# A change to a kernel

A Trainium2 kernel in raw Bass. Each change is traced through the code before it is run; then its result is given, and at the end why.

## The inputs

From the reference program:

~~~python
D_MODEL = 1024
BATCH = 1
SEQ = 256
DEPTH = 1
NORM_EPS = 1e-6
N_BRANCHES = 4
BRANCH_WIDTH = 512
D_FF = 4 * D_MODEL
Q_BLOCK = 128
DN_HEADS = 4
DN_HEAD_DIM = 128
DN_CONV = 4
DN_CHUNK = 64
MLA_HEADS = 4
MLA_Q_RANK = 256
MLA_KV_RANK = 128
MLA_NOPE = 128
MLA_ROPE = 64
MLA_V = 128
MLA_QK_DIM = MLA_NOPE + MLA_ROPE
ROPE_THETA = 10000.0
SG_GROUPS = 4
SG_GROUP_DIM = 128
SG_CHUNK = 128
FOX_HEADS = 4
FOX_HEAD_DIM = 128
IN_SPLITS = (
    3 * DN_HEADS * DN_HEAD_DIM,
    DN_HEADS * DN_HEAD_DIM,
    DN_HEADS,
    DN_HEADS,
    MLA_Q_RANK,
    MLA_KV_RANK,
    MLA_ROPE,
    SG_GROUPS * SG_GROUP_DIM,
    SG_GROUPS * SG_GROUP_DIM,
    3 * FOX_HEADS * FOX_HEAD_DIM,
    FOX_HEADS,
    N_BRANCHES * D_MODEL,
)
D_IN = sum(IN_SPLITS)
DEPTH_2 = 2
PLE_DIM = 256
N_EVEN = (DEPTH_2 + 1) // 2
N_ODD = DEPTH_2 // 2
SSD_HEADS = 16
SSD_HEAD_DIM = 64
SSD_INNER = SSD_HEADS * SSD_HEAD_DIM
SSD_GROUPS = 2
SSD_HPG = SSD_HEADS // SSD_GROUPS
SSD_STATE = 128
def setup_inputs(seed=0):
    out = dict(first_inputs(seed))
    for name, value in second_inputs(seed + 1).items():
        if name != "x":
            out[name + "_2"] = value
    return out
def setup_inputs(seed=0):
    import zlib
    import numpy as np
    out = dict(_drawn_inputs(seed))
    spreads = {}
    factors = {'mla_q_norm_g': 5.233,
     'mla_kv_norm_g': 3.37,
     'mla_qk_q_g': 5.053,
     'mla_qk_k_g': 5.242,
     'fox_q_norm_g': 4.035,
     'fox_k_norm_g': 4.323,
     'ssd_conv_b_2': 8.0,
     'ssd_d_2': 47.886,
     'ssd_norm_w_2': 200.0,
     'b_qkv_2': 8.0,
     'attn_sinks_2': 8.0,
     'b_o_2': 5.099,
     'b_ple_gate_2': 8.0,
     'dn_a_log': 32.6,
     'sg_v_norm_g': 3.476,
     'dn_dt_bias': 8.0,
     'dn_out_norm_g': 3.189}
    for name, (base, spread) in spreads.items():
        noise = np.random.default_rng([zlib.crc32(name.encode()), seed]).standard_normal(out[name].shape)
        drawn = base * np.exp(spread * noise) if base else spread * noise
        out[name] = jnp.asarray(drawn.astype(out[name].dtype))
    for name, factor in factors.items():
        out[name] = (out[name] * factor).astype(out[name].dtype)
    return out
~~~

## The kernel

This version passes the check below. Parts that the changes do not touch are left out, as marked.

~~~python
from contextlib import ExitStack
import numpy as np
import concourse.bass as bass
from concourse import mybir
F32 = mybir.dt.float32
F32R = mybir.dt.float32r
I32 = mybir.dt.int32
ACT = mybir.ActivationFunctionType
ALU = mybir.AluOpType
AX_X = mybir.AxisListType.X
P = 128
TOK = 256
NT = TOK // P
D = 1024
KD = D // P
# ... lines 16 to 19 left out
W = 512
# ... lines 21 to 23 left out
IN_SIZES = (3 * W, W, DN_H, DN_H, MLA_QR, MLA_KVR, ROPE, W, W, 3 * W, DN_H, 4 * D)
# ... lines 25 to 29 left out
DFF2 = ((8 * D + 3 * 256 - 1) // (3 * 256)) * 256
KF2 = DFF2 // P
PLE = 256
AH, AKV, AD = 16, 4, 64
M_XBC, M_DT, M_B = D, D + XBC, D + XBC + SSD_H
M_C, M_H = M_B + D, M_B + 2 * D
ALPHA = 4 ** 0.25
ZA, ZB = 336, 344
UK = 2
RAW = 5
# ... lines 40 to 47 stand in the diff
    if width == SSD_H + ZA:
        return (c0, SSD_H), (0, ZA)
    return ((c0, width),)
def gemm_plan():
    g = []
    for j, n in enumerate(("dq", "dk", "dv")):
        g.append((n, "w_in", KD, O_DN + j * W, W, "F"))
    g.append(("abc", "w_in", KD, O_A, ABC + DN_H, "T"))
    g.append(("z", "w_in", KD, O_Z, W, "T"))
    for j, n in enumerate(("fq", "fk", "fv")):
        g.append((n, "w_in", KD, O_FOX + j * W, W, "T"))
    g.append(("sv", "w_in", KD, O_SV, W, "T"))
    g.append(("su", "w_in", KD, O_SU, W, "F"))
    def gates(i):
        for c in range(2):
            g.append((f"gate{i}_{c}", "w_in", KD, O_GATE + i * D + c * W, W, "T"))
    def branch(i):
        for c in range(2):
            g.append((f"br{i}_{c}", f"w_branch{i}", 4, c * W, W, "T"))
    gates(0)
    branch(0)
    for j in range(2):
        g.append((f"uq{j}", "mla_w_uq", 2, j * 2 * QK, 2 * QK, "T"))
    for j in range(2):
        g.append((f"ukv{j}", "mla_w_ukv", 1, j * W, W, "T"))
# ... lines 73 to 75 left out
    for c in range(2):
        g.append((f"wo{c}", "w_out", KD, c * W, W, "T"))
    for c in range(DFF // W):
        g.append((f"f1_{c}", "w_ff1", KD, c * W, W, "F"))
    for c in range(2):
        g.append((f"f2_{c}", "w_ff2", DFF // P, c * W, W, "T"))
    for c in range(3):
        if c == 2:
            g.append(("dt", "w_in_mix", KD, M_DT, SSD_H + ZA, "T"))
        g.append((f"xbc{c}", "w_in_mix", KD, M_XBC + c * W, W, "F"))
    for c in range(2):
        g.append((f"mz{c}", "w_in_mix", KD, ZA + c * ZB, ZB, "T"))
    for c in range(2):
        for n, o in (("sc", M_C), ("sh", M_H), ("sb", M_B)):
            g.append((f"{n}{c}", "w_in_mix", KD, o + c * W, W, "F"))
    for part, k0 in (("a", KD), ("b", 0)):
        for c in range(2):
# ... lines 93 to 100 stand in the diff
                for c in range(2):
                    g.append((f"ao{c}{part}", "w_o", kt, c * W, W, "T", k0))
        for c in range(2):
            g.append((f"pw{i}_{c}", f"w_ple{i}", 2, c * W, W, "T"))
        for c in range(-(-DFF2 // W)):
            w = min(W, DFF2 - c * W)
            g.append((f"fg{i}_{c}", f"w_gate{i}", KD, c * W, w, "F"))
            g.append((f"fu{i}_{c}", f"w_up{i}", KD, c * W, w, "F"))
        for c in range(2):
            g.append((f"fd{i}_{c}", f"w_down{i}", KF2, c * W, W, "T"))
        for c in range(2):
            g.append((f"pg{i}_{c}", f"w_pgate{i}", KD, c * W, W, "T"))
    chunks, units, left = {}, [], [0, 0]
    for n, (name, w, kt, c0, width, mode, *k0) in enumerate(g):
        first, k0 = len(units), k0[0] if k0 else 0
        for k in range(0, kt, UK):
            units.append((w, k0 + k, min(UK, kt - k), c0, width))
        if name not in PARTIAL:
# ... lines 119 to 121 left out
TURNS = (("x1", KD), ("oa", 4), ("cqkv", 3), ("merged", KD), ("x2", KD), ("x3", KD), ("p0", 2), ("y", KD),
         ("x4", KD), ("x5", KD), ("x6", KD), ("p1", 2), ("x7", KD), ("x8", KD))
HALVES = 4
def turn_plan():
    plan, at = {}, 0
# ... lines 127 to 132 left out
def const_table():
    i = np.arange(P)
    same = (i[:, None] // 64) == (i[None, :] // 64)
    parts = {
# ... lines 137 to 140 left out
        "ident": np.eye(P),
# ... lines 142 to 156 left out
    at, cols = 0, []
# ... lines 158 to 161 left out
    return np.ascontiguousarray(np.concatenate(cols, axis=1))
# ... lines 163 to 170 left out
    out, at = {}, 0
# ... lines 172 to 175 left out
def build(nc, a, out):
    chunks, units = gemm_plan()
    turns = turn_plan()
# ... lines 179 to 183 left out
    with ctx:
# ... lines 185 to 191 left out
        X = sb("X", [P, NT, D])
        XThi = sb("XThi", [P, KD, TOK], F32R)
        XTlo = sb("XTlo", [P, KD, TOK], F32R)
# ... lines 195 to 201 left out
        rs = sb("rs", [P, 16])
# ... lines 203 to 213 left out
        ident = con("ident")
# ... lines 215 to 227 left out
        attn_sum2 = sb("attn_sum2", [P, 2, 4, 2])
# ... lines 229 to 292 left out
        PThi = sb("PThi", [P, 2, TOK], F32R)
        PTlo = sb("PTlo", [P, 2, TOK], F32R)
# ... lines 295 to 300 left out
        moments = sb("moments", [P, NT, 2])
# ... lines 302 to 307 left out
        lnr = sb("lnr", [P, 5, D])
        pin = sb("pin", [P, NT, PLE])
# ... lines 310 to 339 left out
        bo = sb("bo", [P, D], where=m5)
# ... lines 341 to 358 left out
        pm = ctx.enter_context(nc.psum_tensor("pm", [P, 4, BANK], F32))
# ... lines 360 to 367 left out
        S = {n: sem(n) for n in names}
# ... lines 369 to 378 left out
        def begun(name, n):
            return chunks[name][1] + n
# ... lines 381 to 412 left out
        def _(sp_):
            sp_.dma_start(X[:, 0, :], a["x"][0:P, :]).then_inc(S["x_in"], 16)
            sp_.dma_start(X[:, 1, :], a["x"][P:2 * P, :]).then_inc(S["x1_in"], 16)
# ... lines 416 to 427 left out
            sp_.dma_start(rows_out[:, :, 0:W], X[:, :, 0:W]).then_inc(S["out_done"], 16)
            for t in range(NT):
                sp_.wait_ge(S["x_end"], 4 + t)
                sp_.dma_start(rows_out[:, t, W:D], X[:, t, W:D]).then_inc(S["out_done"], 16)
            sp_.wait_ge(S["out_done"], 48)
        @block.gpsimd
        def _(pool):
            for u, (w, k, nk, c0, width) in enumerate(units):
                pool.wait_ge(S["w_hi"], u + 1)
                nc.gpsimd.tensor_tensor(wlo[:, u % SPLIT, 0:nk, 0:width], raw[:, u % RAW, 0:nk, 0:width],
                                        whi[:, u % SPLIT, 0:nk, 0:width].bitcast(F32),
                                        ALU.subtract).then_inc(S["w_lo"], 1)
        @block.scalar
        def _(act):
            seq = [0]
            def link(ins):
                seq[0] += 1
                ins.then_inc(S["act_seq"], 1)
                act.wait_ge(S["act_seq"], seq[0])
# ... lines 447 to 451 left out
            def high_halves(until):
                while split[0] < min(until, len(units)):
                    u = split[0]
                    w, k, nk, c0, width = units[u]
                    act.wait_ge(s_raw[u % RAW], 16 * arrived[u])
                    if u >= SPLIT:
                        act.wait_ge(S["w_used"], u - SPLIT + 1)
                    fn(whi[:, u % SPLIT, 0:nk, 0:width], raw[:, u % RAW, 0:nk, 0:width],
                       ACT.Copy).then_inc(S["w_hi"], 1)
                    split[0] += 1
            def ready(name):
                high_halves(landed(name) + AHEAD)
                act.wait_ge(S["w_used"], landed(name))
# ... lines 465 to 468 left out
            def turn(name, hi, gain=None, first=0, stop=None):
                g0, n, nf = turns[name]
                for g in range(first, n if stop is None else stop):
                    k = min(2, nf - 2 * g)
                    act.wait_ge(S["t_pe"], g0 + g + 1)
                    bank = pm[:, (g0 + g) % 4, 0:k * TOK].rearrange("p (f t) -> p f t", t=TOK)
                    if gain is None:
                        fn(hi[:, 2 * g:2 * g + k, :], bank, ACT.Copy).then_inc(S["t_hi"], 1)
                    else:
                        for f in range(k):
                            last = fn(hi[:, 2 * g + f, :], bank[:, f, :], ACT.Copy, scale=gain(2 * g + f))
                        last.then_inc(S["t_hi"], 1)
            def turn_tile(name, hi, t):
                g0 = turns[name][0]
                for h in range(2):
                    g = g0 + 2 * t + h
                    act.wait_ge(S["t_pe"], g + 1)
                    bank = pm[:, g % 4, :].rearrange("p (f t) -> p f t", t=P)
                    fn(hi[:, 4 * h:4 * h + 4, t * P:(t + 1) * P], bank, ACT.Copy).then_inc(S["t_hi"], 1)
# ... lines 488 to 502 left out
            rstd(rs[:, 0:NT], ss[:, 0:NT], D, eps6).then_inc(S["rstd"], 1)
            act.wait_ge(S["cols"], 1)
            fn(colA[:], pm[:, 0, 0:n_a], ACT.Copy)
            fn(colB[:], pm[:, 0, P:P + n_b], ACT.Copy).then_inc(S["cols"], 1)
            act.wait_ge(S["cols"], 2)
# ... lines 508 to 555 left out
            for s in range(6):
                for hf in range(2):
                    act.wait_ge(S["dn_t1"], 2 * s + hf + 1)
                    cols = slice(hf * TOK, (hf + 1) * TOK)
                    fn((d_t1 if s else d_x)[:, cols], pm[:, 2 * hf, 0:TOK], ACT.Copy).then_inc(S["dn_t1c"], 1)
# ... lines 561 to 563 left out
            fn(merged[:], fx[:, :, 0:D], ACT.Square).then_inc(S["f_sq"], 1)
# ... lines 565 to 600 left out
            rstd(rs[:, 0:8], ss[:, 0:8], DH, eps6).then_inc(S["dn_orn"], 1)
# ... lines 602 to 609 left out
            act.wait_ge(S["t_lo"], turns["oa"][0] + turns["oa"][1])
# ... lines 611 to 633 left out
            for i in range(2):
                act.wait_ge(S["m_ss"], i + 1)
                rstd(rs[:, 8 * i:8 * i + 8], ss[:, 8 * i:8 * i + 8], QK, eps6).then_inc(S["m_rn"], 1)
# ... lines 637 to 706 left out
            rstd(rs[:, 0:NT], ss[:, 0:NT], D, eps6).then_inc(S["rstd"], 1)
# ... lines 708 to 721 left out
            act.dma_start(pin[:], a["p0"].rearrange("(t p) d -> p t d", p=P)).then_inc(S["p_in"], 16)
# ... lines 723 to 729 left out
            turn("p0", PThi)
# ... lines 731 to 737 left out
            high_halves(begun("xbc2", 2) + AHEAD)
# ... lines 739 to 744 left out
            high_halves(begun("mz1", 1) + AHEAD)
# ... lines 746 to 749 left out
            high_halves(begun("mz1", 3) + AHEAD)
            act.wait_ge(S["s_st"], 1)
            fn(hst[:], pm[:, 2:4, :].rearrange("p a b -> p (a b)"), ACT.Copy).then_inc(S["s_stc"], 1)
            def squares(b):
                act.wait_ge(S["b_yd"], b + 1)
                t, cols = b // 2, slice((b % 2) * W, (b % 2 + 1) * W)
                return fn((xe, hst)[t][:, cols], yd[:, t, cols], ACT.Square, accum_out=ss[:, b:b + 1])
            for hb in range(8):
# ... lines 758 to 760 left out
                if hb == 1:
                    leave("mz1", zz[:, :, ZA + ZB:D], ACT.Silu)
                    logs()
                if hb in (1, 4, 7):
                    high_halves(begun("sc0", (1, 4, 7).index(hb)) + AHEAD)
# ... lines 766 to 769 left out
            rstd(rs[:, 0:4], ss[:, 0:4], W, eps5).then_inc(S["y_ss"], 1)
# ... lines 771 to 774 left out
                fn(BYhi[:, 8 + 4 * c:12 + 4 * c, :], accF(f"sb{c}"), ACT.Copy).then_inc(S["c_hi"], 1)
            high_halves(landed("mo1a") + AHEAD)
            turn("y", BYhi[:, 0:8, :], lambda f: bcol("ssd_norm_w", f))
            def load_rows(i):
                for j, n in enumerate(("ln_mix_g", "ln_mix_b", "ln_ffn_g", "ln_ffn_b", "b_ple_gate")):
# ... lines 780 to 785 stand in the diff
                rstd(rs[:, t:t + 1], moments[:, t, 1:2], 1, eps5).then_inc(S["ln_rs"], 1)
            def feed_forward(i):
                mixed = landed(("mo1b", "ao1c")[i])
                high_halves(mixed - (APART, 2)[i] + SPLIT)
                logs()
# ... lines 791 to 793 left out
                turn_tile(("x4", "x7")[i], XThi, 0)
                leave(f"pw{i}_0", pwt[:, 0])
                turn_tile(("x4", "x7")[i], XThi, 1)
                leave(f"pw{i}_1", pwt[:, 1])
                for c in range(-(-DFF2 // W)):
                    k = 6 * i + c
                    nf = chunks[f"fg{i}_{c}"][4] // P
                    if k:
                        act.wait_ge(S["h_x"], k)
                    leave(f"fg{i}_{c}", sg[:, 0:nf, :], ACT.Silu)
# ... lines 804 to 806 left out
                high_halves(landed(f"fd{i}_0") + AHEAD)
                down = landed(f"fd{i}_1")
                high_halves(down - APART + SPLIT)
# ... lines 810 to 812 left out
                turn_tile(("x5", "x8")[i], XThi, 0)
                layer_norm(2 * i + 1, 1)
                turn_tile(("x5", "x8")[i], XThi, 1)
                def sigmoid(part, view):
                    act.wait_ge(S["g_x"], 2 * i + part + 1)
                    fn(view, view, ACT.Sigmoid).then_inc(S["g_s"], 1)
                high_halves(landed(f"pg{i}_0") + AHEAD)
                sigmoid(0, accT(f"pg{i}_0"))
                if i == 0:
                    high_halves(landed("pg0_1") - 1 + AHEAD)
                    turn("x6", XThi, stop=2)
                    high_halves(landed("pg0_1") + AHEAD)
                    sigmoid(1, accT("pg0_1"))
                else:
                    for t in range(NT):
                        sigmoid(1 + t, accT("pg1_1")[:, t])
            feed_forward(0)
            logs()
# ... lines 831 to 838 stand in the diff
                for f in range(4):
                    last = fn(aqT[:, 4 * c + f, :], accF(f"aq{c}")[:, f, :], ACT.Identity,
# ... lines 841 to 846 stand in the diff
            last.then_inc(evac_at("ak")[0], 1)
            act.wait_ge(*evac_at("ak"))
            for kv in range(AKV):
# ... lines 850 to 856 stand in the diff
                act.wait_ge(S["a_s"], st + 5)
                for j in range(2):
                    sc = scores(st)[:, j]
                    fn(sc[:, 0:P], sc[:, 0:P], ACT.Exp, bias=neg[:, j, 0:1], accum_out=total[:, j, 0:1])
                    fn(sc[:, P:3 * P], sc[:, P:3 * P], ACT.Exp, bias=neg[:, j, 1:2], accum_out=total[:, j, 1:2])
# ... lines 862 to 883 left out
        def _(v):
            seq = [0]
            V = nc.vector
            def link(ins):
                seq[0] += 1
                ins.then_inc(S["dve_seq"], 1)
                v.wait_ge(S["dve_seq"], seq[0])
            def turn(name, hi, lo, gain=None, first=0, stop=None):
                g0, n, nf = turns[name]
                for g in range(first, n if stop is None else stop):
                    k = min(2, nf - 2 * g)
                    v.wait_ge(S["t_hi"], g0 + g + 1)
                    bank = pm[:, (g0 + g) % 4, 0:k * TOK].rearrange("p (f t) -> p f t", t=TOK)
                    if gain is None:
                        V.tensor_tensor(lo[:, 2 * g:2 * g + k, :], bank, hi[:, 2 * g:2 * g + k, :].bitcast(F32),
                                        ALU.subtract).then_inc(S["t_lo"], 1)
                    else:
                        for f in range(k):
                            last = V.scalar_tensor_tensor(
# ... lines 903 to 917 stand in the diff
                return V.tensor_scalar(out_, sums, 1.0 / n, eps, ALU.mult, ALU.add)
            def refine(out_, r, x, y):
                link(V.tensor_tensor(y, x, r, ALU.mult))
                link(V.scalar_tensor_tensor(out=y, in0=y, scalar=-0.5, in1=r, op0=ALU.mult, op1=ALU.mult))
                return V.scalar_tensor_tensor(out=out_, in0=y, scalar=1.5, in1=r, op0=ALU.add, op1=ALU.mult)
            def refine_columns(first, n):
                cols = [slice(c, c + 1) for c in range(first, first + n)]
                for c in cols:
                    last = V.tensor_scalar(rw[:, c], rv[:, c], rs[:, c], rs[:, c], ALU.mult, ALU.mult)
                link(last)
                for c in cols:
                    last = V.tensor_scalar(rw[:, c], rw[:, c], -0.5, 1.5, ALU.mult, ALU.add)
                link(last)
                for c in cols:
                    last = V.tensor_scalar(rs[:, c], rw[:, c], rs[:, c], None, ALU.mult)
                link(last)
            def softplus_tail(x, y, n, bank, first=64, step=64):
                at = [bank[:, first + step * i:first + step * i + NT * n].rearrange("p (t h) -> p t h", t=NT) for i in range(3)]
# ... lines 936 to 955 left out
            link(variance(rv[:, 0:NT], ss[:, 0:NT], D, 1e-6))
            refine_columns(0, NT)
            v.wait_ge(S["eye"], 1)
            for t in range(NT):
                last = V.tensor_scalar(scale[:, t, :], pm[:, 3, 0:P], rs[:, t:t + 1], None, ALU.mult)
            last.then_inc(S["xn"], 1)
            v.wait_ge(S["cols"], 2)
# ... lines 963 to 1035 left out
            V.tensor_tensor(gcs[:, 2:4, :], sums[:, 2:4, :], gcs[:, 0:2, :], ALU.subtract).then_inc(S["dn_gcs"], 1)
# ... lines 1037 to 1068 left out
            V.tensor_tensor(by_tile(d_y), con("identc").unsqueeze(1).to_broadcast([P, 8, 64]), by_tile(d_mls[0]),
                            ALU.subtract).then_inc(S["dn_y1"], 1)
# ... lines 1071 to 1074 left out
            for s in range(2, 6):
                for hf in range(2):
                    half = slice(hf * TOK, (hf + 1) * TOK)
# ... lines 1078 to 1089 left out
            for hf in range(2):
                half = slice(hf * TOK, (hf + 1) * TOK)
                v.wait_ge(S["dn_pq"], 8 + hf + 1)
                V.tensor_tensor(d_y[:, half], d_y[:, half], pm[:, 2 * hf, 0:TOK], ALU.subtract).then_inc(S["dn_y"], 1)
# ... lines 1094 to 1159 left out
            for g in range(4):
                half = pm[:, g // 2, (g % 2) * TOK:(g % 2 + 1) * TOK].rearrange("p (n t) -> p n t", n=NT)
# ... lines 1162 to 1176 left out
            V.tensor_tensor(BRlo[:, branch_tiles(2), :].rearrange("p a b -> p (a b)"), spatial,
                            BRhi[:, branch_tiles(2), :].rearrange("p a b -> p (a b)").bitcast(F32),
                            ALU.subtract).then_inc(S["s_lo"], 1)
# ... lines 1180 to 1231 left out
            def output_low1(st):
                v.wait_ge(S["a_hi"], st + 1)
                V.tensor_tensor(heads_tiles(BRlo, st), pm[:, 2 * (st % 2), :], heads_tiles(BRhi, st).bitcast(F32),
                                ALU.subtract).then_inc(S["a_lo"], 1)
# ... lines 1236 to 1268 left out
            for c in range(DFF // W):
# ... lines 1270 to 1278 left out
                V.tensor_tensor(FFlo[:, 4 * c:4 * c + 4, :], f1s[:], FFhi[:, 4 * c:4 * c + 4, :].bitcast(F32),
                                ALU.subtract).then_inc(S["f1_lo"], 1)
# ... lines 1281 to 1332 left out
            V.tensor_tensor(acs[:, 2, :], sums[:, 2, :], acs[:, 0, :], ALU.subtract).then_inc(S["s_acc"], 1)
# ... lines 1334 to 1357 left out
            def short_output(c):
# ... lines 1359 to 1362 left out
                V.tensor_tensor(BYlo[:, 8 + 4 * c:12 + 4 * c, :], accF(f"sb{c}"),
                                BYhi[:, 8 + 4 * c:12 + 4 * c, :].bitcast(F32), ALU.subtract)\
# ... lines 1365 to 1367 left out
            def decays(hb):
                c, first = hb // 4, 8 * (hb // 2 % 2) + 4 * (hb % 2)
                v.wait_ge(S["b_row"], hb + 1)
                for r in range(4):
                    row = pm[:, row_bank(hb), r * P:(r + 1) * P]
                    last = V.scalar_tensor_tensor(out=row, in0=row, scalar=acs[:, c, first + r:first + r + 1],
                                                  in1=con("strict"), op0=ALU.subtract, op1=ALU.mult)
# ... lines 1375 to 1404 left out
            for k in range(4):
                last = V.tensor_scalar(y4[:, k, :], y4[:, k, :], rs[:, k:k + 1], None, ALU.mult)
            last.then_inc(S["y_n"], 1)
            short_output(0)
            short_input(1)
            short_output(1)
            turn("y", BYhi[:, 0:8, :], BYlo[:, 0:8, :], lambda f: bcol("ssd_norm_w", f))
            def staged(turned, t, c):
# ... lines 1413 to 1442 stand in the diff
                        v.wait_ge(S["w_used"], landed(name))
                        residual(n, name, turned, 0, 0)
                        residual(n, name, turned, 0, 1).then_inc(evac_at(name)[0], 1)
                        v.wait_ge(*evac_at(name))
                        for t in range(NT):
                            V.bn_stats(stats[:, t, 0, :], staged(turned, t, 0))
                    else:
# ... lines 1450 to 1463 stand in the diff
                    k = 6 * i + c
                    nf = chunks[f"fg{i}_{c}"][4] // P
                    v.wait_ge(S["w_used"], landed(f"fu{i}_{c}"))
                    v.wait_ge(*evac_at(f"fg{i}_{c}"))
                    if k:
# ... lines 1469 to 1474 left out
                    V.tensor_tensor(Hlo[:, 4 * c:4 * c + nf, :], fh[:, 0:nf, :],
                                    Hhi[:, 4 * c:4 * c + nf, :].bitcast(F32), ALU.subtract).then_inc(S["h_lo"], 1)
                layer_norm(2 * i + 1, 2, (f"fd{i}_0", f"fd{i}_1"), ("x5", "x8")[i])
                def gate(part, c, t, whole=True):
                    cols = slice(c * W, (c + 1) * W)
                    name = f"pg{i}_{c}"
                    n = len(range(*t.indices(NT)))
                    gate = accT(name)[:, t]
                    V.tensor_tensor(gate, gate, lnr[:, 4, cols].unsqueeze(1).to_broadcast([P, n, W]), ALU.add)\
                        .then_inc(S["g_x"], 1)
                    v.wait_ge(S["g_s"], 2 * i + part + 1)
                    v.wait_ge(*evac_at(f"pw{i}_{c}"))
                    link(V.tensor_tensor(gate, gate, pwt[:, c, t], ALU.mult))
                    last = V.tensor_tensor(X[:, t, cols], gate, X[:, t, cols], ALU.add)
                    last.then_inc(S["x_end"], 1)
                    v.wait_ge(S["x_end"], 2 * i + part + 1)
                    if whole:
                        V.engine_nop().then_inc(evac_at(name)[0], 1)
                both = slice(0, NT)
                v.wait_ge(S["w_used"], landed(f"pg{i}_0"))
                gate(0, 0, both)
                if i == 0:
                    turn("x6", XThi, XTlo, stop=2)
                    v.wait_ge(S["w_used"], landed("pg0_1"))
                    gate(1, 1, both)
                else:
                    v.wait_ge(S["t_half"], 5)
                    gate(1, 1, slice(0, 1), False)
                    v.wait_ge(S["w_used"], landed("pg1_1"))
                    gate(2, 1, slice(1, 2))
            feed_forward(0)
            turn("x6", XThi, XTlo, first=2)
            turn("p1", PThi, PTlo)
            V.tensor_scalar(nsink[:], headv("attn_sinks"), -1.0, None, ALU.mult)
            v.wait_ge(*evac_at("ak"))
            wmask = span("causal1", "causal2").unsqueeze(1).to_broadcast([P, 2, 3 * P])
            def masked(st):
# ... lines 1512 to 1514 left out
                link(V.scalar_tensor_tensor(out=sc, in0=sc, scalar=AD ** -0.5, in1=wmask, op0=ALU.mult, op1=ALU.add))
# ... lines 1516 to 1519 left out
                V.tensor_tensor(score_side(st, 1), score_side(st, 1), sink, ALU.subtract).then_inc(S["a_s"], 1)
# ... lines 1521 to 1528 left out
            def output_low(st):
                v.wait_ge(S["a_hi"], st + 5)
                V.tensor_tensor(ATlo[:, st, :], pm[:, 2 * (st % 2), 0:TOK], AThi[:, st, :].bitcast(F32),
                                ALU.subtract).then_inc(S["a_lo"], 1)
# ... lines 1533 to 1536 left out
            v.wait_ge(S["q_in"], 32)
            V.tensor_tensor(av[:], accT("av"), bv[:].unsqueeze(1).to_broadcast([P, NT, AKV * AD]), ALU.add)\
                .then_inc(evac_at("av")[0], 1)
            for st in range(8):
                if st < 7:
                    weighted(st + 1)
# ... lines 1543 to 1548 stand in the diff
        def _(pe):
            T = nc.tensor
            def turn(name, src, first=0, stop=None):
                g0, n, nf = turns[name]
                for g in range(first, n if stop is None else stop):
                    if g0 + g >= 4:
                        pe.wait_ge(S["t_lo"], g0 + g - 3)
                    for f in range(min(2, nf - 2 * g)):
                        for t in range(NT):
                            k = 2 * g + f
# ... lines 1559 to 1572 stand in the diff
                n, _, _, _, _, _, left = chunks[name]
                before = left - 1 if name not in PARTIAL else left
                if before and name not in CONTINUED:
                    pe.wait_ge(evac[n % 2], before)
            def unit_T(name, u, hi, lo, t):
                n, first, _, kt, width, _, _ = chunks[name]
                s, tok = u % SPLIT, slice(t * P, (t + 1) * P)
                o = acc[:, n % 2, t, 0:width]
                for i in range(units[u][2]):
                    k = UK * (u - first) + i
                    wh, wl = whi[:, s, i, 0:width], wlo[:, s, i, 0:width]
                    T.matmul(o, hi[:, k, tok], wh, start=k == 0 and name not in CONTINUED, stop=False)
# ... lines 1585 to 1596 stand in the diff
                        if t == 1:
# ... lines 1598 to 1605 stand in the diff
                if start == 0:
                    enter(name)
                for u in range(first + start, end if stop is None else first + stop):
                    if ready is not None:
                        pe.wait_ge(*ready(u - first))
                    pe.wait_ge(S["w_lo"], u + 1)
                    s = u % SPLIT
                    for i in range(units[u][2]):
                        k = UK * (u - first) + i
                        wh, wl = whi[:, s, i, 0:width], wlo[:, s, i, 0:width]
                        done, opens = ends and k == kt - 1, begins and k == 0
                        if mode == "T":
                            for t in range(NT):
                                tok = slice(t * P, (t + 1) * P)
                                o = acc[:, n % 2, t, 0:width]
                                T.matmul(o, hi[:, k, tok], wh, start=opens, stop=False)
                                T.matmul(o, hi[:, k, tok], wl, start=False, stop=False)
                                last = T.matmul(o, lo[:, k, tok], wh, start=False, stop=done)
                        else:
                            for f in range(width // P):
                                o = acc[:, n % 2, f // 2, (f % 2) * TOK:(f % 2 + 1) * TOK]
                                fs = slice(f * P, (f + 1) * P)
                                T.matmul(o, wh[:, fs], hi[:, k, :], start=opens and f % 2 == 0, stop=False,
                                         skip_group_check=True)
                                T.matmul(o, wh[:, fs], lo[:, k, :], start=False, stop=False, skip_group_check=True)
                                last = T.matmul(o, wl[:, fs], hi[:, k, :], start=False, stop=done,
                                                skip_group_check=True)
                    last.then_inc(S["w_used"], 1)
# ... lines 1634 to 1638 left out
            T.transpose(pm[:, 3, 0:P], ident, ident).then_inc(S["eye"], 1)
            pe.wait_ge(S["r_in"], 32)
            T.transpose(pm[:, 0, 0:n_a], rowsA[0:n_a, :], ident[0:n_a, 0:n_a])
            T.transpose(pm[:, 0, P:P + n_b], rowsB[0:n_b, :], ident[0:n_b, 0:n_b]).then_inc(S["cols"], 1)
            pe.wait_ge(S["x1_in"], 16)
            pe.wait_ge(S["cols"], 2)
            pe.wait_ge(S["xn"], 1)
            for k in range(KD):
                for t in range(NT):
                    last = T.matmul(pm[:, k // 2, (k % 2) * TOK + t * P:(k % 2) * TOK + (t + 1) * P],
                                    X[:, t, k * P:(k + 1) * P], scale[:, t, :], start=True, stop=True)
                if k % 2:
                    last.then_inc(S["t_pe"], 1)
            product("dq", XThi, XTlo, ready=turned("x1"))
# ... lines 1653 to 1687 left out
            for h in range(4):
                for t in range(NT):
                    i = (h * NT + t) * P
                    for j in range(2):
                        at, cols = i // 2, slice(i + 64 * j, i + 64 * j + 64)
# ... lines 1693 to 1730 left out
            for i in range(8):
                at, cols = slice(64 * i, 64 * i + 64), slice(P * i, P * i + P)
# ... lines 1733 to 1772 left out
            def half(name, hi, lo, u, i):
# ... lines 1774 to 1841 left out
            pe.wait_ge(*turned("cqkv")(1))
# ... lines 1843 to 1940 left out
            pe.wait_ge(S["p_in"], 16)
# ... lines 1942 to 1945 left out
            pe.wait_ge(*turned("p0")(0))
# ... lines 1947 to 1988 left out
            def heads_out(hb):
                b, half = hb // 2, hb % 2
                pe.wait_ge(S["b_m"], hb + 1)
                if b and not half:
                    pe.wait_ge(S["b_yd"], b)
                for r in range(4):
                    at = (4 * half + r) * SSD_D
# ... lines 1996 to 2013 left out
            for c in range(2):
                product(f"mo{c}a", BYhi[:, KD:], BYlo[:, KD:], ready=lambda j: (S["c_lo"], j // 2 + 1))
            pe.wait_ge(S["y_n"], 1)
            turn("y", yd)
            product("mo0b", BYhi[:, 0:KD], BYlo[:, 0:KD], ready=turned("y"))
# ... lines 2019 to 2052 stand in the diff
                if st == 4:
                    pe.wait_ge(*evac_at("aq1"))
                kv = st // 2
                for j in range(2):
                    r = slice(64 * j, 64 * j + 64)
                    keys = akr[r, kv // 2, :] if kv % 2 == j else akd[r, kv, :]
# ... lines 2059 to 2061 left out
            def transposed(st):
                pe.wait_ge(S["a_p"], st + 5)
                for h in range(2):
                    for j in range(3):
                        last = T.transpose(scores(st)[:, h, j * P:(j + 1) * P],
                                           wS2[:, st % 2, h, j * P:(j + 1) * P], ident)
                last.then_inc(S["a_pt"], 1)
            def mixed(st):
                kv = st // 2
                pe.wait_ge(S["a_ptc"], st + 5)
                for j in range(2):
                    o = pm[64 * j:64 * j + 64, 2 * (st % 2), 0:TOK]
                    pt = wPT2[:, st % 2, j]
                    mm(o, av[:, 0, kv * AD:(kv + 1) * AD], pt[:, 0:2 * P], stop=False)
                    last = mm(o[:, P:TOK], av[:, 1, kv * AD:(kv + 1) * AD], pt[:, 2 * P:3 * P], start=False)
                last.then_inc(S["a_o"], 1)
            def query(k):
                half("aq1", XThi, XTlo, k // 2, k % 2)
            def out_tile(name, at, i):
                half(name, AThi[:, at:at + 2], ATlo[:, at:at + 2], 0, i)
            def between(st):
                if st == 0:
                    query(2)
                elif st == 1:
                    query(4)
                elif st == 2:
                    query(6)
                    query(7)
                elif st == 3:
                    out_tile("ao1a", 0, 0)
                elif st == 4:
                    out_tile("ao0b", 2, 0)
                elif st == 5:
                    out_tile("ao1b", 2, 0)
                else:
                    half("ao0c", AThi[:, 4:8], ATlo[:, 4:8], 0, st - 6)
# ... lines 2098 to 2104 left out
                    out_tile("ao0a", 0, 0)
                    out_tile("ao0a", 0, 1)
                elif st == 3:
                    out_tile("ao1a", 0, 1)
                elif st == 4:
                    out_tile("ao0b", 2, 1)
                elif st == 5:
                    out_tile("ao1b", 2, 1)
            product("av", XThi, XTlo, 0, 2)
            pe.wait_ge(*turned("p1")(0))
            pe.wait_ge(*evac_at("aq0"))
# ... lines 2116 to 2131 left out
            tiles_apart("ao1c", AThi[:, 4:8], ATlo[:, 4:8], True, apart=2)
# ... lines 2133 to 2173 left out
~~~

## The check

Each version is built for the chip and then run in the instruction-level simulator with its race detector on. The run must end, and the outputs must be finite and agree with the reference within bounds. A version can fail by a data race, a semaphore race, a deadlock, NaN or inf, wrong values, a read of memory that it has not written, or a refusal by the build. The simulator fills memory that was never written with NaN and refuses most reads of bytes that still belong to an earlier tile.

## Change 1, to the kernel above

~~~diff
--- before.py
+++ after.py
@@ -40,8 +40,8 @@
 SPLIT = 6
 APART = 4
 AHEAD = SPLIT - 1
-PARTIAL = ("mo0a", "mo1a", "ao0a", "ao1a", "ao0b", "ao1b")
-CONTINUED = ("mo0b", "mo1b", "ao0b", "ao1b", "ao0c", "ao1c")
+PARTIAL = ("aq0a", "aka", "mo0a", "mo1a", "ao0a", "ao1a", "ao0b", "ao1b")
+CONTINUED = ("aq0", "ak", "mo0b", "mo1b", "ao0b", "ao1b", "ao0c", "ao1c")
 def pieces(c0, width):
     if width == ABC + DN_H:
         return (c0, ABC), (O_FF, DN_H)
@@ -93,8 +93,9 @@
             g.append((f"mo{c}{part}", "w_out_mix", KD, c * W, W, "T", k0))
     for i in range(2):
         if i == 1:
-            g.append(("aq0", "w_qkv", KD, 0, W, "F"))
-            g.append(("ak", "w_qkv", KD, D, AKV * AD, "F"))
+            for part, k0 in (("a", 0), ("", 4)):
+                g.append((f"aq0{part}", "w_qkv", 4, 0, W, "F", k0))
+                g.append((f"ak{part}", "w_qkv", 4, D, AKV * AD, "F", k0))
             g.append(("av", "w_qkv", KD, D + AKV * AD, AKV * AD, "T"))
             g.append(("aq1", "w_qkv", KD, W, W, "F"))
             for part, k0, kt in (("a", 0, 2), ("b", 2, 2), ("c", 4, 4)):
@@ -780,6 +781,7 @@
                     act.dma_start(lnr[:, j, :], a[f"{n}{i}"].partition_broadcast(P)).then_inc(S["ln_in"], 16)
             act.wait_ge(S["t_lo"], turns["y"][0] + turns["y"][1])
             load_rows(0)
+            act.dma_start(pin[:], a["p1"].rearrange("(t p) d -> p t d", p=P)).then_inc(S["p_in"], 16)
             high_halves(landed("mo0b") + AHEAD)
             def layer_norm(n, t):
                 act.wait_ge(S["ln_sum"], 2 * n + t + 1)
@@ -831,8 +833,7 @@
             load_rows(1)
             act.dma_start(bv[:], a["b_v"].partition_broadcast(P)).then_inc(S["q_in"], 16)
             act.dma_start(bo[:], a["b_o"].partition_broadcast(P)).then_inc(S["q_in"], 16)
-            act.dma_start(pin[:], a["p1"].rearrange("(t p) d -> p t d", p=P)).then_inc(S["p_in"], 16)
-            high_halves(begun("aq0", 2) + AHEAD)
+            high_halves(begun("aka", 1) + AHEAD)
             turn("x6", XThi, first=2)
             def queries(c):
                 ready(f"aq{c}")
@@ -841,6 +842,7 @@
                               bias=bcol("b_qk", 4 * c + f))
                 last.then_inc(evac_at(f"aq{c}")[0], 1)
             queries(0)
+            turn("p1", PThi)
             ready("ak")
             for f in range(2):
                 last = fn(akr[:, f, :], accF("ak")[:, f, :], ACT.Identity, bias=bcol("b_qk", 8 + f))
@@ -850,7 +852,6 @@
                 here, there = 64 * (kv % 2), 64 * (1 - kv % 2)
                 last = fn(akd[there:there + 64, kv, :], akr[here:here + 64, kv // 2, :], ACT.Copy)
             last.then_inc(S["a_kd"], 1)
-            turn("p1", PThi)
             high_halves(landed("av") + AHEAD)
             def exponentials(st):
                 neg, total = attn_neg2[:, st % 2], attn_sum2[:, st % 2]
@@ -903,15 +904,13 @@
                                 out=lo[:, 2 * g + f, :], in0=bank[:, f, :], scalar=gain(2 * g + f),
                                 in1=hi[:, 2 * g + f, :].bitcast(F32), op0=ALU.mult, op1=ALU.subtract)
                         last.then_inc(S["t_lo"], 1)
-            def turn_tile(name, hi, lo, t):
-                g0 = turns[name][0]
-                for h in range(2):
-                    g = g0 + 2 * t + h
-                    v.wait_ge(S["t_hi"], g + 1)
-                    bank = pm[:, g % 4, :].rearrange("p (f t) -> p f t", t=P)
-                    part = slice(4 * h, 4 * h + 4), slice(t * P, (t + 1) * P)
-                    V.tensor_tensor(lo[:, part[0], part[1]], bank, hi[:, part[0], part[1]].bitcast(F32),
-                                    ALU.subtract).then_inc(S["t_lo"], 1)
+            def turn_half(name, hi, lo, t, h):
+                g = turns[name][0] + 2 * t + h
+                v.wait_ge(S["t_hi"], g + 1)
+                bank = pm[:, g % 4, :].rearrange("p (f t) -> p f t", t=P)
+                part = slice(4 * h, 4 * h + 4), slice(t * P, (t + 1) * P)
+                V.tensor_tensor(lo[:, part[0], part[1]], bank, hi[:, part[0], part[1]].bitcast(F32),
+                                ALU.subtract).then_inc(S["t_lo"], 1)
             def scratch(bank, n, at=0):
                 return pm[:, bank, at:at + n]
             def variance(out_, sums, n, eps):
@@ -1413,30 +1412,28 @@
                 return pm[:, (turns[turned][0] + 2 * t + c) % 4, :]
             def residual(n, name, turned, c, t):
                 x = staged(turned, t, c)
-                last = V.scalar_tensor_tensor(out=x, in0=X[:, t, c * W:(c + 1) * W], scalar=ALPHA,
+                last = V.scalar_tensor_tensor(out=x, in0=X[:, t, c * W:(c + 1) * W], scalar=1.0 if n == 2 else ALPHA,
                                               in1=accT(name)[:, t], op0=ALU.mult, op1=ALU.add)
-                if n == 2:
-                    link(last)
-                    last = V.tensor_tensor(x, x, bo[:, c * W:(c + 1) * W], ALU.add)
                 return last
             def summed(n, turned, t):
                 link(V.bn_stats(stats[:, t, 1, :], staged(turned, t, 1)))
                 V.bn_aggr(moments[:, t, :], stats[:, t].rearrange("p c s -> p (c s)")).then_inc(S["ln_sum"], 1)
-            def normed(n, at, turned, t):
+            def centred(n, at, turned, t, c):
+                x = staged(turned, t, c)
+                return V.scalar_tensor_tensor(out=x, in0=x, scalar=moments[:, t, 0:1],
+                                              in1=lnr[:, at, c * W:(c + 1) * W], op0=ALU.subtract, op1=ALU.mult)
+            def scaled(at, turned, t, c):
+                cols = slice(c * W, (c + 1) * W)
+                V.scalar_tensor_tensor(out=X[:, t, cols], in0=staged(turned, t, c), scalar=rs[:, t:t + 1],
+                                       in1=lnr[:, at + 1, cols], op0=ALU.mult, op1=ALU.add).then_inc(S["xh"], 1)
+            def first_half(n, at, turned, t):
                 v.wait_ge(S["ln_sum"], 2 * n + t + 1)
                 link(variance(rv[:, t:t + 1], moments[:, t, 1:2], 1, 1e-5))
                 v.wait_ge(S["ln_in"], 16 * 5 * (n // 2 + 1))
-                for c in range(2):
-                    x = staged(turned, t, c)
-                    last = V.scalar_tensor_tensor(out=x, in0=x, scalar=moments[:, t, 0:1],
-                                                  in1=lnr[:, at, c * W:(c + 1) * W], op0=ALU.subtract, op1=ALU.mult)
-                link(last)
+                link(centred(n, at, turned, t, 0))
                 v.wait_ge(S["ln_rs"], 2 * n + t + 1)
                 refine_columns(t, 1)
-                for c in range(2):
-                    cols = slice(c * W, (c + 1) * W)
-                    V.scalar_tensor_tensor(out=X[:, t, cols], in0=staged(turned, t, c), scalar=rs[:, t:t + 1],
-                                           in1=lnr[:, at + 1, cols], op0=ALU.mult, op1=ALU.add).then_inc(S["xh"], 1)
+                scaled(at, turned, t, 0)
             def layer_norm(n, at, products, turned):
                 for c, name in enumerate(products):
                     if c == 0:
@@ -1450,14 +1447,30 @@
                         v.wait_ge(S["t_half"], n + 1)
                         link(residual(n, name, turned, 1, 0))
                         summed(n, turned, 0)
-                        normed(n, at, turned, 0)
+                        first_half(n, at, turned, 0)
+                        link(centred(n, at, turned, 0, 1))
+                        scaled(at, turned, 0, 1)
                         v.wait_ge(S["w_used"], landed(name))
                         residual(n, name, turned, 1, 1).then_inc(evac_at(name)[0], 1)
                         v.wait_ge(*evac_at(name))
-                        summed(n, turned, 1)
-                        turn_tile(turned, XThi, XTlo, 0)
-                        normed(n, at, turned, 1)
-                        turn_tile(turned, XThi, XTlo, 1)
+                        if n % 2:
+                            turn_half(turned, XThi, XTlo, 0, 0)
+                            turn_half(turned, XThi, XTlo, 0, 1)
+                            summed(n, turned, 1)
+                            first_half(n, at, turned, 1)
+                            link(centred(n, at, turned, 1, 1))
+                            turn_half(turned, XThi, XTlo, 1, 0)
+                            scaled(at, turned, 1, 1)
+                            turn_half(turned, XThi, XTlo, 1, 1)
+                        else:
+                            summed(n, turned, 1)
+                            first_half(n, at, turned, 1)
+                            turn_half(turned, XThi, XTlo, 0, 0)
+                            link(centred(n, at, turned, 1, 1))
+                            scaled(at, turned, 1, 1)
+                            turn_half(turned, XThi, XTlo, 1, 0)
+                            turn_half(turned, XThi, XTlo, 0, 1)
+                            turn_half(turned, XThi, XTlo, 1, 1)
             layer_norm(0, 0, ("mo0b", "mo1b"), "x4")
             def feed_forward(i):
                 for c in range(-(-DFF2 // W)):
@@ -1543,6 +1556,11 @@
                 output_low(st)
                 if st < 6:
                     masked(st + 2)
+                if 1 < st < 6:
+                    t, cols = (st - 2) // 2, slice(st % 2 * W, (st % 2 + 1) * W)
+                    last = V.scalar_tensor_tensor(out=X[:, t, cols], in0=X[:, t, cols], scalar=ALPHA, in1=bo[:, cols],
+                                                  op0=ALU.mult, op1=ALU.add)
+            link(last)
             layer_norm(2, 0, ("ao0c", "ao1c"), "x7")
             feed_forward(1)
         @block.tensor
@@ -1559,14 +1577,16 @@
                             last = T.transpose(pm[:, (g0 + g) % 4, f * TOK + t * P:f * TOK + (t + 1) * P],
                                                src[:, t, k * P:(k + 1) * P], ident)
                     last.then_inc(S["t_pe"], 1)
+            def turn_half(name, n, t, h):
+                g = turns[name][0] + 2 * t + h
+                pe.wait_ge(S["xh"], 4 * n + 2 * t + h + 1)
+                for f in range(4):
+                    k = 4 * h + f
+                    last = T.transpose(pm[:, g % 4, f * P:(f + 1) * P], X[:, t, k * P:(k + 1) * P], ident)
+                last.then_inc(S["t_pe"], 1)
             def turn_tile(name, n, t):
-                for h in range(2):
-                    g = turns[name][0] + 2 * t + h
-                    pe.wait_ge(S["xh"], 4 * n + 2 * t + h + 1)
-                    for f in range(4):
-                        k = 4 * h + f
-                        last = T.transpose(pm[:, g % 4, f * P:(f + 1) * P], X[:, t, k * P:(k + 1) * P], ident)
-                    last.then_inc(S["t_pe"], 1)
+                turn_half(name, n, t, 0)
+                turn_half(name, n, t, 1)
             def turned(name):
                 return lambda j: (S["t_lo"], turns[name][0] + j + 1)
             def enter(name):
@@ -1585,12 +1605,16 @@
                     T.matmul(o, hi[:, k, tok], wl, start=False, stop=False)
                     last = T.matmul(o, lo[:, k, tok], wh, start=False, stop=k == kt - 1 and name not in PARTIAL)
                 return last
-            def tiles_apart(name, hi, lo, half, between=None, apart=APART):
+            def tiles_apart(name, hi, lo, half, between={}, apart=APART, ready=None):
                 n, first, end, kt, width, mode, left = chunks[name]
                 if end - first == apart:
                     enter(name)
                 for t in range(NT):
                     for u in range(end - apart, end):
+                        if (t, u - end + apart) in between:
+                            between[t, u - end + apart]()
+                        if ready is not None:
+                            pe.wait_ge(*ready(t, u - first))
                         if t == 0:
                             pe.wait_ge(S["w_lo"], u + 1)
                         last = unit_T(name, u, hi, lo, t)
@@ -1598,8 +1622,6 @@
                             last.then_inc(S["w_used"], 1)
                     if t == 0 and half:
                         last.then_inc(S["t_half"], 1)
-                    if t == 0 and between is not None:
-                        between()
             def product(name, hi, lo, start=0, stop=None, ready=None):
                 n, first, end, kt, width, mode, left = chunks[name]
                 begins, ends = name not in CONTINUED, name not in PARTIAL
@@ -2019,34 +2041,35 @@
             tiles_apart("mo1b", BYhi[:, 0:KD], BYlo[:, 0:KD], True)
             def feed_forward(i):
                 a_turn, b_turn = (("x4", "x5"), ("x7", "x8"))[i]
-                for c in range(2):
-                    product(f"pw{i}_{c}", PThi, PTlo, ready=lambda j: turned(("p0", "p1")[i])(0))
-                    turn_tile(a_turn, 2 * i, c)
+                def p_turned(t, j):
+                    return turned(("p0", "p1")[i])(0)
+                tiles_apart(f"pw{i}_0", PThi, PTlo, False, {(1, 0): lambda: turn_tile(a_turn, 2 * i, 0)}, 1, p_turned)
+                tiles_apart(f"pw{i}_1", PThi, PTlo, False, {(1, 0): lambda: turn_half(a_turn, 2 * i, 1, 0)}, 1, p_turned)
+                turn_half(a_turn, 2 * i, 1, 1)
                 n = -(-DFF2 // W)
                 for c in range(n):
-                    product(f"fg{i}_{c}", XThi, XTlo, ready=None if c else lambda j: turned(a_turn)(HALVES - 1))
+                    product(f"fg{i}_{c}", XThi, XTlo, ready=None if c else lambda j: turned(a_turn)(1 + 2 * (j // 2)))
                     product(f"fu{i}_{c}", XThi, XTlo)
                 product(f"fd{i}_0", Hhi, Hlo, ready=lambda j: (S["h_lo"], n * i + j // 2 + 1))
                 product(f"fd{i}_1", Hhi, Hlo, 0, KF2 // UK - APART)
                 tiles_apart(f"fd{i}_1", Hhi, Hlo, True)
                 turn_tile(b_turn, 2 * i + 1, 0)
-                pe.wait_ge(*turned(b_turn)(1))
-                def second():
-                    turn_tile(b_turn, 2 * i + 1, 1)
-                    pe.wait_ge(*turned(b_turn)(3))
-                tiles_apart(f"pg{i}_0", XThi, XTlo, False, second)
+                tiles_apart(f"pg{i}_0", XThi, XTlo, False, {(0, 3): lambda: turn_half(b_turn, 2 * i + 1, 1, 0), (1, 1): lambda: turn_half(b_turn, 2 * i + 1, 1, 1)},
+                            ready=lambda t, j: turned(b_turn)(2 * t + j // 2))
             feed_forward(0)
             product("pg0_1", XThi, XTlo, 0, 3)
             pe.wait_ge(S["x_end"], 1)
             turn("x6", X, stop=2)
             product("pg0_1", XThi, XTlo, 3)
-            product("aq0", XThi, XTlo, 0, 2, ready=turned("x6"))
+            product("aq0a", XThi[:, 0:4], XTlo[:, 0:4], ready=turned("x6"))
+            product("aka", XThi[:, 0:4], XTlo[:, 0:4], 0, 1)
             pe.wait_ge(S["x_end"], 2)
             turn("x6", X, first=2)
-            product("aq0", XThi, XTlo, 2, ready=turned("x6"))
-            product("ak", XThi, XTlo)
+            product("aka", XThi[:, 0:4], XTlo[:, 0:4], 1)
+            product("aq0", XThi[:, 4:8], XTlo[:, 4:8], ready=lambda j: turned("x6")(2 + j))
             pe.wait_ge(S["p_in"], 32)
             turn("p1", pin)
+            product("ak", XThi[:, 4:8], XTlo[:, 4:8])
             def score(st):
                 if st >= 2:
                     pe.wait_ge(S["a_lo"], st + 3)
~~~

### Trace

1. Hunks in order.
- Plan: `aq0` and `ak` become `aq0a, aka, aq0, ak`, with kt 4 each.
- Act: the `p1` load into `pin` moves up, `high_halves(begun("aka", 1) + AHEAD)` changes, and `turn("p1", PThi)` moves before `ready("ak")`.
- Vector: `turn_half`; `residual` with scalar 1.0 for n == 2; `centred`, `scaled`, `first_half`; two half orders; four X updates in the `st` loop, then `link(last)`.
- Tensor: `turn_half`, a dict `between` and `ready` in `tiles_apart`, the pw, fg and pg orders, and the split queries and keys.

2. Split chunks. The four names sit at n, n+1, n+2, n+3, so `aq0a`/`aq0` share one `acc[:, n % 2]` and `aka`/`ak` the other. Each has 2 units, 8 in all as before. `av` keeps its parity. `aq0` has `begins` False and `aq0a` has `ends` False, so the sum carries on. For `aq0`, k runs 0..3 on `XThi[:, 4:8]`, and its weight rows start at k0 = 4. The operands match.

3. Does PE get stuck there? `aq0a` waits for x6 groups 0 and 1, which are turned inside `feed_forward(0)`. `enter("aka")` waits for the evacuation of `pg0_1`, the `engine_nop` after x_end 2. That needs `sigmoid(1, ...)`, which needs `pg0_1` finished. Act's `high_halves(begun("aka", 1) + 5)` ends at unit first_aka+5 and waits for w_used >= first_aka, which `aq0a` supplies. `aq0` waits for groups 2 and 3 through `turned("x6")(2 + j)`. No cycle forms.

4. `p1`. PE issues `turn("p1", pin)` after `aq0` and before `ak`. Act turns it after `queries(0)` and before `ready("ak")`, and Vector after x6. The bank is that of x6 group 0, and PE waits t_lo >= g0-3, which is that group. The early DMA overwrites `pin`; act has already passed `turn("p0", PThi)`, whose t_pe wait follows the p0 transposes. The 16 increments of p0 had arrived before PE read, so `p_in` 32 is unambiguous.

5. Even layer norms, taking n = 0. `scaled` raises xh to 1 and 2 for tile 0, and `first_half(…, 1)` to 3. PE: pw0 tile 0, `turn_tile` 0, pw0 tile 1, pw1 tile 0, `turn_half` (1,0) on xh 3, pw1 tile 1, `turn_half` (1,1) on xh 4. Vector finishes `first_half` of tile 1 before its first t_hi wait. That needs ln_rs 2 from act; the call is in left-out lines 791 to 793. The old `normed` of tile 1 also needed it before tile 1 could be turned, and no printed line between act's two `turn_tile` calls supplies it. The move asks for it before `turn_half(…, 0, 0)`, and act's `layer_norm` itself waits only on ln_sum, already raised.

6. Is t_lo still meaningful when Vector turns (0,0), (1,0), (0,1), (1,1)? Counts 1 and 2 cover h = 0 of both tiles. The fg ready is `1 + 2 * (j // 2)`: j = 0, 1 wait for g0+2, reading k 0..3; j = 2, 3 wait for g0+4, reading k 4..7. The t_hi waits use g itself and act goes in plain order. The counts agree with the data.

7. Odd norms, taking n = 1. Vector turns tile 0 first, then xh reaches 7, `turn_half` (1,0), `scaled` (xh 8), `turn_half` (1,1). PE does (1,0) before unit 3 of tile 0, then tile 1 unit 0 waits for t_lo g0+3, and (1,1) comes before unit 1 on xh 8. Each wait has its producer ahead of it. `staged(t, c)` and group 2t+c are the same bank, and xh from `scaled` releases it to PE. Vector's `centred` on (1,1) precedes that release.

8. `tiles_apart` for pw: one unit, apart 1, so `end - first == apart` and `enter` runs. `unit_T` opens at k 0 and w_used rises at t = 1. The `mo1b` and `ao1c` calls still bind correctly.

9. X updates. st 2, 3, 4, 5 give (t, c) = (0,0), (0,1), (1,0), (1,1), each once. `bo` is covered by `v.wait_ge(S["q_in"], 32)`; the x6 transposes of X are covered by Vector's t_hi waits. Values: ALPHA*X + bo, then plus acc, as before.

10. `link(last)` after the loop. `last` is the instruction issued at st = 5, yet its increment of `dve_seq` is attached only after st 6 and 7 are emitted. Let seq be s when it is issued. On the machine it raises the semaphore to s+1 at its own place. At st = 6 Vector issues `weighted(7)` and `output_low(6)`, at st = 7 `output_low(7)`. `output_low` has no link. If `weighted(7)` holds a link, that link records seq s+1 and waits `dve_seq >= s+1`, which the st 5 update already meets. The wait no longer covers its own instruction, and every later link in that stretch is one short, until the final link brings the count back level.

11. Does `weighted` link? Its body is in left-out lines 1521 to 1528. The printed lines show what it stands between: act leaves exponentials in PSUM with sums in `total`, while PE's `transposed` reads `wS2` after `a_p`. Normalising with a sink term takes dependent small Vector steps (a denominator, its reciprocal, a scaling), and this engine's code puts `link` around such steps. The Trainium skill's VectorE page says that a [P,1] statistic used as the next op's scalar operand is read stale without a semaphore, so DRAIN does not rescue it. The link is not printed, so it stays an inference, though a strong one.

12. Consequence: the last step's statistic at st = 7 would be read with nothing ordering it after its writer on Vector, an unordered read-after-write in SBUF. The final `link(last)` still meets its count, so nothing hangs.

13. Weighing. The matmul splits, half turns and DMA move all close. The late `then_inc` on an old instruction shifts the `dve_seq` count for whatever links `weighted(7)` holds. The forecast is a data race between Vector's own instructions there; the remaining chance is that `weighted` has no link.

Verdict before the run: it fails with a data race (chance of passing: 20 in 100).

### Result

The version failed with a data race.

~~~text
RaceCondition: Single-core race (core 0)
READ(attn_sum2) without proper synchronization with prior op WRITE(attn_sum2) which is DVE instruction #697, but this READ is only synchronized with DVE instructions through #696.
Prior Instruction I-4820 : DVE TensorTensor wait:S[a_e]>=12 out=[dt.float32@attn_sum2_set+8:[[16, 128], [1, 4]]] in=[dt.float32@pm_set+1416:[[2048, 128], [1, 4]], dt.float32@attn_sum2_set+8:[[16, 128], [1, 4]]] op=AluOpType.add  update:S[dve_seq]++1
Current Instruction I-4822 : DVE Reciprocal wait:S[dve_seq]>=197 out=[dt.float32@attn_inv2_set+8:[[16, 128], [1, 4]]] in=[dt.float32@attn_sum2_set+8:[[16, 128], [1, 4]]]  update:S[dve_seq]++1
~~~

## Trying a fix

Step 10 found it. I-4820, DVE #697, writes `attn_sum2` under `a_e` >= 12, which is st 7. Its `dve_seq` increment is the 198th, because the unlinked st 5 update already supplied one, so the wait >= 197 of I-4822 covers only through #696.

~~~diff
--- before.py
+++ after.py
@@ -1559,7 +1559,6 @@
                 if 1 < st < 6:
                     t, cols = (st - 2) // 2, slice(st % 2 * W, (st % 2 + 1) * W)
-                    last = V.scalar_tensor_tensor(out=X[:, t, cols], in0=X[:, t, cols], scalar=ALPHA, in1=bo[:, cols],
-                                                  op0=ALU.mult, op1=ALU.add)
-            link(last)
+                    link(V.scalar_tensor_tensor(out=X[:, t, cols], in0=X[:, t, cols], scalar=ALPHA, in1=bo[:, cols],
+                                                op0=ALU.mult, op1=ALU.add))
             layer_norm(2, 0, ("ao0c", "ao1c"), "x7")
             feed_forward(1)
~~~

Each X update now raises `dve_seq` and is waited for before a later link is recorded, so every link again waits for its own instruction. `layer_norm(2, ...)` reads X only after all four waits. Three more increments stay inside `link`'s own count, and no wait depends on another engine's later step. The remaining risk is a fault in the second feed-forward or its layer norms, which the stopped run may not have reached. Chance of passing: 90 in 100.

The patched version passed the check.

The run confirms the cause, and the check found no second fault; it was not made on a chip. The patch cures the fault but adds more order than needed: four waits where one linked update at `st == 5` would keep the change's single one. Reading `a_e` >= 12 as st 7 rests on left-out lines, though slot +8 agrees.

## Why change 1 failed

The deciding rule comes from the code of `link`: the count taken at emission must equal the increments issued up to that instruction, so an instruction has to be handed to `link` before any later one is; instructions that do not raise `dve_seq` may stand between. Before the change the printed calls of `link` did that: in `residual` the ALPHA step was linked at once, ahead of the `bo` add. A chip could be harmed in the same way. The Reciprocal reads the sums as a tensor and not as the scalar operand of step 11, but the VectorE page also measures a stale read of the tail of a tile that the previous instruction wrote.

The trace in hindsight. The forecast was right, and step 10 decided it: an increment attached to an instruction only after later ones were linked lets the waits of those links pass without their own instructions. Step 12 placed the stale statistic at st = 7, with which the message agrees.

Step 11 rested on left-out lines 1521 to 1528: that `weighted` holds a link was inferred. The message bears it out, since the add raises `dve_seq` and the Reciprocal waits on it. The changes weighed in steps 2 to 9 all stand in the patched version, which passed. The trace named no second fault, and none showed.

To carry over. When a change calls a helper that both attaches an increment and bumps a Python-side counter, check that no instruction counted on the same semaphore was emitted after the one passed. If one was, recount which increments can meet each wait emitted since.
